# A change to a kernel

A Trainium2 kernel in raw Bass. Each change is traced through the code before it is run; then its result is given, and at the end why.

## The inputs

From the reference program:

~~~python
D_MODEL = 2048
BATCH = 1
SEQ = 256
DEPTH = 2
CHUNK = 64
N_MIXERS = 2
N_A = (DEPTH + N_MIXERS - 1) // N_MIXERS
N_B = DEPTH // N_MIXERS
NORM_EPS = 1e-6
SGU_BLOCK = 128
SGU_WIDTH = 2 * D_MODEL
SGU_GROUPS = 16
SGU_GROUP_DIM = SGU_WIDTH // SGU_GROUPS
MLA_HEADS = 16
Q_LORA_RANK = 448
KV_LORA_RANK = 512
QK_NOPE_DIM = 128
QK_ROPE_DIM = 64
V_HEAD_DIM = 128
MLA_WIDTH = MLA_HEADS * V_HEAD_DIM
ROPE_THETA = 10000.0
Q_BLOCK = 128
DEPTH_2 = 1
HG_HEADS = 8
HG_KDIM = 128
HG_VDIM = 128
HG_QF = HG_HEADS * HG_KDIM
HG_WIDTH = HG_HEADS * HG_VDIM
HG_CHUNK = 64
AT_HEADS = 16
AT_KV_HEADS = 2
AT_HEAD_DIM = 64
AT_GROUP = AT_HEADS // AT_KV_HEADS
AT_WIDTH = AT_HEADS * AT_HEAD_DIM
AT_KV_WIDTH = AT_KV_HEADS * AT_HEAD_DIM
WINDOW = 128
BLOCK = 128
D_FF = 4 * D_MODEL
EPS = 1e-6
SPLIT_SIZES = (HG_QF, HG_QF, HG_WIDTH, HG_WIDTH, AT_WIDTH, AT_KV_WIDTH, AT_KV_WIDTH, D_MODEL, D_MODEL)
D_IN = sum(SPLIT_SIZES)
_drawn_inputs = setup_inputs
def setup_inputs(seed=0):
    out = dict(first_inputs(seed))
    for name, value in second_inputs(seed + 1).items():
        if name != "x":
            out[name + "_2"] = value
    return out
def setup_inputs(seed=0):
    import zlib
    import numpy as np
    out = dict(_drawn_inputs(seed))
    spreads = {}
    factors = {'ada_b': 2.765,
     'sgu_norm_g': 5.411,
     'sgu_b_s': 4.506,
     'mla_q_norm_g': 7.779,
     'mla_kv_norm_g': 3.465,
     'q_norm_2': 3.831,
     'k_norm_2': 5.216,
     'sinks_2': 27.317}
    for name, (base, spread) in spreads.items():
        noise = np.random.default_rng([zlib.crc32(name.encode()), seed]).standard_normal(out[name].shape)
        drawn = base * np.exp(spread * noise) if base else spread * noise
        out[name] = __import__('jax').numpy.asarray(drawn.astype(out[name].dtype))
    for name, factor in factors.items():
        out[name] = (out[name] * factor).astype(out[name].dtype)
    return out
~~~

## The kernel

This version passes the check below. Parts that the changes do not touch are left out, as marked.

~~~python
from collections import namedtuple
from contextlib import ExitStack, contextmanager
import concourse.bass as bass
import numpy as np
from concourse import mybir
ALU = mybir.AluOpType
ACT = mybir.ActivationFunctionType
F32 = mybir.dt.float32
F32R = mybir.dt.float32r
BF16 = mybir.dt.bfloat16
U32 = mybir.dt.uint32
AX = mybir.AxisListType.X
P = 128
T = 2
S = 256
D = 2048
KT = D // P
W2 = 4096
NB = 512
# ... lines 20 to 28 left out
C_ID, C_TRI, C_ROPE, C_MASK, C_DIST, C_SLOPE, C_SIN, C_EVEN, C_END = 0, 128, 256, 512, 896, 1280, 1296, 1552, 1554
# ... lines 30 to 53 left out
    def __init__(self, base=0):
        self.base, self.each, self.turn = base, 0, None
    def at(self, more=0):
# ... lines 57 to 61 left out
        self.raw, self.chunk, self.acc, self.stg, self.tg, self.ada, self.nrm, self.dv, self.ac, self.po, self.head, self.swa, self.hg, self.sq, self.kept, self.bsq, self.sums, self.read = self.by.values()
@contextmanager
def turns(eng, n, n_turns, **each):
    start = {k: c.base for k, c in n.by.items()}
    with eng.Fori(0, n_turns) as i:
# ... lines 67 to 71 left out
    for k, c in n.by.items():
        c.turn, c.base = None, start[k] + n_turns * c.each
# ... lines 74 to 81 left out
LAST_BANKS = 0
# ... lines 83 to 118 left out
FFN_UNITS = tuple(("out", 0, p) for p in range(2)) + tuple((kind, c - (kind == "down"), p) for c in range(4) for kind in ("up", "down")[:1 + (0 < c < 3)] for p in range(2)) + tuple(
# ... lines 120 to 129 left out
Place = namedtuple("Place", "slot landed half part frees pair item")
def ffn_plan():
# ... lines 132 to 135 left out
    for kind, c, b in FFN_UNITS:
        chunks, slabs = (BLOCK_CHUNKS, BLOCK_SLABS) if kind == "last" else (PAIR_CHUNKS, PAIR_SLABS)
# ... lines 138 to 141 left out
        for s in slabs:
            k = slot[s] = min(held, key=held.get)
            loads.append((k, RAWS + held[k] + 1, kind, c, b, s))
# ... lines 145 to 147 left out
        for i, ((s, k), name) in enumerate(zip(chunks, names)):
            mixed = s in "ab"
            places[FFN_CHUNK + len(places)] = Place(slot[name], landed[name], k if mixed else None, None if mixed else k % 2,
                                                    last[name] == i, pairs, None if kind == "last" else i)
        freed += len(slabs)
        pairs += kind != "last"
    return loads, places
FFN_LOADS, FFN_PLACES = ffn_plan()
def last_reads():
# ... lines 157 to 162 left out
    return reads + [(True, q + 1) for q in sorted(FFN_PLACES) if FFN_PLACES[q].frees]
LAST_READS = last_reads()
def build(nc, d, out):
    ctx = ExitStack()
    with ctx:
        def sb(name, shape, dt=F32):
            return ctx.enter_context(nc.sbuf_tensor(name, shape, dt))
        def sem(name):
            return ctx.enter_context(nc.semaphore(name))
        cst = sb("cst", [P, C_END])
        va, vb = sb("va", [P, A_ROWS]), sb("vb", [P, B_ROWS])
        mod = sb("mod", [P, 2, 48])
# ... lines 175 to 180 stand in the diff
        bss = sb("bss", [P, T, 4])
        xss = sb("xss", [P, T, 4])
        early = sb("early", [P, 1])
        cnt = sb("cnt", [P, T, 8, 6])
        agg, nmr = sb("agg", [P, 2 * T]), sb("nmr", [P, T])
        tick = sb("tick", [P, 1])
        a_hi = ctx.enter_context(nc.sbuf_tensor("a_hi", [P, KT, S], F32R, align_bytes=2 * CW))
        a_lo = ctx.enter_context(nc.sbuf_tensor("a_lo", [P, KT, S], F32R, align_bytes=2 * CW))
        hi = ctx.enter_context(nc.sbuf_tensor("hi", [P, CHUNKS, CW], F32R, align_bytes=2 * CW))
        lo = ctx.enter_context(nc.sbuf_tensor("lo", [P, CHUNKS, CW], F32R, align_bytes=2 * CW))
        x = sb("x", [P, T, D])
        v = sb("v", [P, T, W2])
# ... lines 193 to 196 left out
        raw = sb("raw", [P, RAWS, 2 * CW])
        stage = sb("stage", [P, T, NB])
        tf = sb("tf", [P, 2, NB])
        acc, acc_s, acc_b = sb("acc", [P, NB]), sb("acc_s", [P, NB]), sb("acc_b", [P, NB])
        with nc.sbuf_tensor("ws", [P, 16, P], F32) as ws, nc.sbuf_tensor("wt", [P, 16, P], F32) as wt, \
                nc.sbuf_tensor("gain", [P, W2], F32) as gain:
            xt = gain[:, :].rearrange("p (k s) -> p k s", k=KT)
# ... lines 204 to 222 left out
        b_hi = ctx.enter_context(nc.sbuf_tensor("b_hi", [P, KT, S], F32R, align_bytes=2 * CW))
        b_lo = ctx.enter_context(nc.sbuf_tensor("b_lo", [P, KT, S], F32R, align_bytes=2 * CW))
# ... lines 225 to 227 left out
        grow = v[:, 0, 0:D]
# ... lines 229 to 243 left out
        ident = cst[:, C_ID:C_ID + P]
        tri = cst[:, C_TRI:C_TRI + P]
        ps = ctx.enter_context(nc.psum_tensor("ps", [P, 8, NB], F32))
        landed = [sem(f"raw_landed{k}") for k in range(RAWS)]
        hi_ready, lo_ready, chunk_used = (sem(k) for k in ("hi_ready", "lo_ready", "chunk_used"))
        acc_free, stage_free = sem("acc_free"), sem("stage_free")
        small_landed, x_landed, gain_landed, rows_landed = (sem(k) for k in ("small_landed", "x_landed", "gain_landed", "rows_landed"))
        set_up = sem("set_up")
        vec_turned, vec_kept, cond_ready = sem("vec_turned"), sem("vec_kept"), sem("cond_ready")
        ada_read, ada_acc, ada_summed, ada_kept = sem("ada_read"), sem("ada_acc"), sem("ada_summed"), sem("ada_kept")
# ... lines 254 to 260 stand in the diff
            sem(k) for k in ("m_qn_kept", "m_kn_kept", "m_v_kept", "m_roped", "m_scored", "m_maxed", "m_exped", "m_turned", "m_ptk", "m_pv", "m_rcp", "m_out"))
        y_ready = sem("y_ready")
        q_cur, w_scored, w_maxed, w_exped, w_turned, w_ptk, w_pv, w_rcp, w_out = (
            sem(k) for k in ("q_cur", "w_scored", "w_maxed", "w_exped", "w_turned", "w_ptk", "w_pv", "w_rcp", "w_out"))
        h_in, h_fg, h_log, h_turned, h_cumk, h_diff, h_exp, h_prod, h_amm, h_am, h_ktk, h_upd, h_st, h_om, h_sq, h_v1, h_sd1, h_done = (
            sem(f"h_{k}") for k in ("in", "fg", "log", "turned", "cumk", "diff", "exp", "prod", "amm", "am", "ktk", "upd", "st", "om", "sq", "v1", "sd1", "done"))
        q_ss, q_sd, q_normed, q_turned, q_kept = (sem(k) for k in ("q_ss", "q_sd", "q_normed", "q_turned", "q_kept"))
# ... lines 268 to 273 stand in the diff
        wt_zero, h_a_zero = sem("wt_zero"), sem("h_a_zero")
        lb_ready = sem("lb_ready")
        w_mixed, x_mixed, x_mixed_hi, x_mixed_lo, p1_kept, up_relu = (
            sem(k) for k in ("w_mixed", "x_mixed", "x_mixed_hi", "x_mixed_lo", "p1_kept", "up_relu"))
# ... lines 278 to 297 left out
        def sp_pairs(sp, n, w, col, n_turns, k0=0, slabs=4, ada=None):
            for i in range(n_turns):
# ... lines 300 to 303 left out
        def _(sp):
# ... lines 305 to 359 left out
            def head_parts(kind, i, e):
                if kind == "q":
# ... lines 362 to 367 left out
                if kind == "z":
# ... lines 369 to 371 left out
                c0 = 0 if kind == "k" else P
# ... lines 373 to 469 left out
        def act_pairs(act, n, n_turns, dst, func=ACT.Copy, raws=8, last=False):
# ... lines 471 to 494 left out
        def act_pairs_squared(act, n, dst, src, raws=8):
            with turns(act, n, 2, raw=raws, chunk=16, acc=4, stg=0 if dst else 4, bsq=4) as i:
                for b in range(2):
                    cols = bass.ds(i * (2 * NB) + b * NB, NB)
# ... lines 499 to 509 left out
        def act_block_squared(act, n, b):
            cols = slice(b * NB, (b + 1) * NB)
# ... lines 512 to 518 left out
        def act_squares(act, n, src, ready=None):
            for t in range(T):
                if ready is not None:
                    act.wait_ge(x_updated, ready + t + 1)
# ... lines 523 to 561 left out
        def act_x_square(act, n, t, b, updated):
            act.wait_ge(x_updated, updated)
# ... lines 564 to 566 left out
        def act_pair(act, n, i, t, p, layer, rounds_only=False):
# ... lines 568 to 619 left out
        def _(act):
# ... lines 621 to 624 left out
            nc.scalar.activation(cond[:, :], va[:, A_C:A_C + KT], ACT.Silu).then_inc(cond_ready, 1)
# ... lines 626 to 660 left out
            for p in range(PHASES):
                for j in range(PHASE_W):
# ... lines 663 to 665 left out
                    if p < 3 and j == 9:
                        modulated(p + 1)
                        if p == 2:
                            act.dma_start(gain[:, :], d["sgu_norm_g"][0].partition_broadcast(P)).then_inc(gain_landed, 16)
                    if p == 1 and j < 4:
                        place, name = [(rows[:, 0:128], "hg_norm_2"), (rows[:, 128:192], "q_norm_2"), (rows[:, 192:256], "k_norm_2"),
                                       (rows[:, 256:272], "sinks_2")][j]
                        act.dma_start(place, d[name][0].partition_broadcast(P)).then_inc(rows_landed, 16)
# ... lines 674 to 782 left out
            act.dma_start(lb, d["lb_logits_2"][0].partition_broadcast(P)).then_inc(rows_landed, 16)
# ... lines 784 to 839 left out
            banks = n.acc.base // 2 % 2
# ... lines 841 to 1057 left out
        def ada_keep(dve, n, layer, col, bank=7, at=0):
            dve.wait_ge(ada_summed, n.ada.at(1))
            nc.vector.tensor_copy(mod[:, layer, bass.ds(col, 4)], ps[:, bank, at:at + 4]).then_inc(ada_kept, 1)
# ... lines 1061 to 1118 left out
        def dve_pairs(dve, n, n_turns, raws=8, stats=None, ada=None):
            add = dict(raw=raws, chunk=16, acc=4, ada=1 if ada else 0, read=16 if ada else 0, sums=1 if ada else 0)
            with turns(dve, n, n_turns, **add) as i:
# ... lines 1122 to 1132 left out
        def dve_blocks_turning(dve, n, hi_to, lo_to, ada=None):
# ... lines 1134 to 1142 left out
        def layer_in(dve, n, layer):
            then(dve, n, nc.vector.scalar_tensor_tensor(
                out=hscale[:, :], in0=mod[:, layer, 16:32], scalar=1.0, in1=va[:, A_PRE + 16 * layer:A_PRE + 16 * layer + 16],
                op0=ALU.add, op1=ALU.mult))
            dve_split_modulated(dve, n, 8, a_hi, a_lo, scale=lambda k: hscale[:, k:k + 1], shift=lambda k: mod[:, layer, k:k + 1])
        def layer_out(dve, n, layer):
            blocks_norm(dve, n)
            for t in range(T):
                dve.wait_ge(y_gated, 8 * layer + 5 + t)
                nc.vector.scalar_tensor_tensor(out=x[:, t, :], in0=y[:, t, :], scalar=rstd[:, t:t + 1], in1=x[:, t, :],
                                               op0=ALU.mult, op1=ALU.add).then_inc(x_updated, 1)
        def dve_tile_ss(dve, n, t, squares):
            then(dve, n, nc.vector.tensor_reduce(ss[:, t:t + 1], squares[:, t:t + 1, :], AX, ALU.add))
            nc.vector.tensor_scalar(var[:, t:t + 1], ss[:, t:t + 1], 1.0 / D, EPS, ALU.mult, ALU.add).then_inc(n_var, 1)
        def dve_tile_rstd(dve, n, t):
            dve.wait_ge(n_sd, n.nrm.base + 1)
# ... lines 1159 to 1166 stand in the diff
            nc.vector.scalar_tensor_tensor(out=x[:, t, at], in0=y[:, t, at], scalar=rstd[:, t:t + 1], in1=x[:, t, at],
                                           op0=ALU.mult, op1=ALU.add).then_inc(x_updated, 1)
        def dve_x_normal(dve, t, b):
            at = slice(b * NB, (b + 1) * NB)
            nc.vector.tensor_scalar(y[:, t, at], x[:, t, at], rstd[:, t:t + 1], None, ALU.mult).then_inc(n_out, 1)
        def dve_modulated(dve, n, i, t, p, layer, ahead):
            dve.wait_ge(t_turned, n.tg.base + ahead + 1)
            dve.wait_ge(t_kept, n.kept.base + i)
            for e in range(2):
                k = 2 * p + e
                ins = nc.vector.tensor_scalar(turned_x[:, i % 4, e, :], ps[:, 4 + i % 4, e * P:(e + 1) * P],
                                              hscale[:, k:k + 1], mod[:, layer, k:k + 1], ALU.mult, ALU.add)
            ins.then_inc(t_kept, 1)
        def dve_pair(dve, n, i, t, p, layer):
            dve.wait_ge(t_hi, n.tg.base + 1)
            to = slice(t * P, (t + 1) * P)
            if layer is None:
# ... lines 1184 to 1188 left out
            else:
                ks = slice(2 * p, 2 * p + 2)
# ... lines 1191 to 1226 left out
        def dve_sums(dve, n, x2):
            then(dve, n, nc.vector.tensor_tensor(sums, x2[0][:, 0:4, :].bitcast(F32), x2[1][:, 0:4, :].bitcast(F32), ALU.add))
# ... lines 1229 to 1231 left out
            then(dve, n, nc.vector.tensor_tensor(a11, a11, a22, ALU.subtract))
            nc.vector.tensor_tensor(a12, a12, a11, ALU.subtract).then_inc(x_mixed, 1)
        def dve_sums_lo(dve, k, x_set):
# ... lines 1235 to 1242 stand in the diff
        @block.vector
        def _(dve):
            n = Counts()
# ... lines 1246 to 1264 left out
            def modulated(p):
                dve.wait_ge(ada_kept, 1 + n.ada.base)
                k4, c4 = slice(4 * p, 4 * p + 4), slice(16 + 4 * p, 20 + 4 * p)
# ... lines 1268 to 1359 left out
            dve_pairs(dve, n, 2, 12, ada=(1, 8))
            then(dve, n, nc.vector.tensor_tensor(mod[:, 0, 32:48], mod[:, 0, 32:48], vb[:, B_ADA + 32:B_ADA + 48], ALU.add))
# ... lines 1362 to 1368 stand in the diff
                if b == 1:
                    ada_keep(dve, n, 1, 24)
# ... lines 1371 to 1376 left out
            dve.wait_ge(ada_kept, 1 + n.ada.base)
            then(dve, n, nc.vector.tensor_tensor(mod[:, 1, 0:32], mod[:, 1, 0:32], vb[:, B_ADA + 48:B_ADA + 80], ALU.add))
            nc.vector.scalar_tensor_tensor(out=hscale[:, :], in0=mod[:, 1, 16:32], scalar=1.0, in1=va[:, A_PRE + 16:A_PRE + 32],
                                           op0=ALU.add, op1=ALU.mult).then_inc(scales, 1)
# ... lines 1381 to 1387 stand in the diff
                if b == 3:
                    dve.wait_ge(acc_free, n.acc.base + 4)
# ... lines 1390 to 1395 left out
            dve.wait_ge(block_sq, 2 + n.bsq.base)
            dve_tile_rstd(dve, n, 0)
# ... lines 1398 to 1404 stand in the diff
            dve_x_update(dve, 1, 1)
            dve_modulated(dve, n, 2, *PAIRS[2], 1, 1)
# ... lines 1407 to 1446 left out
            def rotate(bank, c0, to, signal):
                first, second, sin = slice(0, 64), slice(64, P), slice(C_SIN, C_SIN + S)
# ... lines 1449 to 1528 left out
            dve.wait_ge(ada_kept, 1 + n.ada.base)
# ... lines 1530 to 1544 left out
            for k in range(4):
                piece = slice(k * S, (k + 1) * S)
# ... lines 1547 to 1553 left out
            dve_steps(dve, n, 8)
            banks = (n.acc.base + 6) // 2 % 2
            n.acc.base += 6
# ... lines 1557 to 1563 stand in the diff
                if b == 3:
                    dve.wait_ge(acc_free, n.acc.base + 5)
                dve_x_update(dve, 0, b)
# ... lines 1567 to 1572 left out
            dve_tile_rstd(dve, n, 0)
            normal = lambda t, *blocks: [dve_x_normal(dve, t, b) for b in blocks]
            pairs = lambda *which: [dve_pair(dve, n, i, *TILE_PAIRS[i], None) for i in which]
# ... lines 1576 to 1582 stand in the diff
            pairs(0, 1)
            dve_x_update(dve, 1, 2)
            dve.wait_ge(acc_free, n.acc.base + 6)
# ... lines 1586 to 1611 left out
            def head_norms(k):
# ... lines 1613 to 1615 left out
                for t in range(T):
                    yh = y[:, t, 64 * h0:64 * h1].rearrange("p (h c) -> p h c", c=64)
                    ins = nc.vector.tensor_tensor(yh, yh, nrm[:, 2, t, h0:h1].unsqueeze(2).broadcast_to([P, h1 - h0, 64]), ALU.mult)
                then(dve, n, ins)
                for t in range(T):
                    yh = y[:, t, 64 * h0:64 * h1].rearrange("p (h c) -> p h c", c=64)
                    if k:
                        ins = nc.vector.tensor_tensor(yh, yh, rows[:, 128:192].unsqueeze(1).broadcast_to([P, 8, 64]), ALU.mult)
                    else:
                        for e in range(2):
                            nc.vector.tensor_tensor(kdup[:, t, :, e * 64:(e + 1) * 64], yh,
                                                    rows[:, 192:256].unsqueeze(1).broadcast_to([P, 2, 64]), ALU.mult)
                        ins = nc.vector.tensor_copy(v_at[:, t, :], y[:, t, 1152:1280])
                ins.then_inc(q_normed, 1)
            def heads_kept(first, last):
                for g in range(first, last):
# ... lines 1632 to 1635 left out
                    else:
                        for e in range(2):
                            r = slice(64 * e, 64 * e + 64)
# ... lines 1639 to 1657 left out
            def mixed_turn(half, i, first=False, last=False):
# ... lines 1659 to 1682 left out
                for k, at in ((0, 31), (1, 63)):
                    ins = nc.vector.tensor_tensor(h_d[:, k, :].rearrange("p (c s) -> p c s", s=64), cum,
                                                  cum[:, :, at:at + 1].broadcast_to([P, 4, 64]), ALU.subtract)
# ... lines 1686 to 1774 left out
            banks = LAST_BANKS
            dve.wait_ge(stage_free, 2 + STAGED - 8)
            for t, c0, c1 in ((0, 0, NB), (1, 0, NB // 2), (1, NB // 2, NB)):
# ... lines 1778 to 1781 left out
                at = slice(D - NB + c0, D - NB + c1)
                nc.vector.tensor_tensor(x[:, t, at], x[:, t, at], ps[:, banks + t, c0:c1], ALU.add).then_inc(x_done, 1)
# ... lines 1784 to 1790 left out
        def pool_pairs(pool, n, n_turns, op):
            with turns(pool, n, n_turns, acc=4, stg=4) as i:
# ... lines 1793 to 1797 left out
        def _(pool):
# ... lines 1799 to 1802 left out
            for first in (ada_kept, m_pv, h_done, w_scored):
# ... lines 1804 to 1827 left out
            for b in range(4):
                c = slice(b * NB, (b + 1) * NB)
# ... lines 1830 to 1836 left out
                    tt(v[:, t, c], v[:, t, c], y[:, t, c], ALU.mult).then_inc(vu_done, 1)
                pool.wait_ge(vu_done, 2 * b + 2)
                pool_take(pool, n, lambda t: tt(v[:, t, c], v[:, t, c], stage[:, t, :], ALU.mult))
# ... lines 1840 to 1855 stand in the diff
            for g in range(4):
                pool.wait_ge(acc_free, n.acc.at(6))
                pool.wait_ge(m_out, 2 + 8 * (g + 1))
                for t in range(T):
                    o = v[:, t, D + g * NB:D + (g + 1) * NB]
# ... lines 1861 to 1869 stand in the diff
            for e in range(2):
                pool.wait_ge(h_a_zero, 1 + e)
                nc.gpsimd.memset(kt_all[64 * e:64 * e + 64, :, 1 - e, :], 0.0).then_inc(h_a_zero, 1)
            pool.wait_ge(h_a_zero, 3)
            pool.wait_ge(lb_ready, 1)
            for half in range(2):
                pool.wait_ge(q_kept, (3, 5)[half])
                with turns(pool, n, 4, swa=2, hg=1, po=1, acc=4) as i:
# ... lines 1878 to 1880 left out
                    cols = bass.ds(i * P + half * 512, P)
                    wide = lambda a: a.unsqueeze(1).broadcast_to([P, T, P])
                    pool.wait_ge(h_in, 3 * n.hg.at() + 1)
                    tt(h_f[:, :, :], h_f[:, :, :], wide(oml[:, cols]), ALU.mult).then_inc(po_step, 1)
                    n.po.base += 1
                    pool.wait_ge(po_step, n.po.at())
                    tt(h_f[:, :, :], h_f[:, :, :], wide(lb[:, cols]), ALU.add).then_inc(h_fg, 1)
                    pool.wait_ge(h_fg, n.hg.at(1))
                    tt(h_k[:, :, :], ones[:, :].unsqueeze(1).broadcast_to([P, T, P]), h_f[:, :, :], ALU.subtract).then_inc(h_kf, 1)
# ... lines 1890 to 1893 left out
            for b in range(4):
                c, e = slice(b * NB, (b + 1) * NB), slice(D + b * NB, D + (b + 1) * NB)
# ... lines 1896 to 1898 left out
                for t in range(T):
                    tt(v[:, t, c], v[:, t, c], v[:, t, e], ALU.add).then_inc(y_ready, 1)
# ... lines 1901 to 1913 left out
            for b in range(3):
                pool_take(pool, n, lambda t: add_x(t, lambda base: slice(b * NB, (b + 1) * NB)))
# ... lines 1916 to 1924 left out
        def pe_chunk(pe, n, x2, s, k0, kts, width, first, last):
            c = n.chunk.base % CHUNKS
            pe.wait_ge(hi_ready, n.chunk.at(1))
            for t in range(T):
                for j in range(kts):
                    w = slice(j * (CW // kts), j * (CW // kts) + width)
                    for x, begins in ((x2[0], first and j == 0), (x2[1], False)):
                        nc.tensor.matmul(ps[:, 2 * s + t, 0:width], x[:, k0 + j, t * P:(t + 1) * P], hi[:, c, w], start=begins, stop=False)
            pe.wait_ge(lo_ready, n.chunk.at(1))
            for t in range(T):
                for j in range(kts):
                    w = slice(j * (CW // kts), j * (CW // kts) + width)
                    ins = nc.tensor.matmul(ps[:, 2 * s + t, 0:width], x2[0][:, k0 + j, t * P:(t + 1) * P], lo[:, c, w],
# ... lines 1938 to 1940 left out
        def pe_block(pe, n, x2, kts=KT, k0=0, step=2, width=NB, extra=None, place=lambda k: k, ends=True):
            pe.wait_ge(acc_free, n.acc.at(2))
            s = n.acc.base // 2 % 2
            for c in range(kts // step):
                pe_chunk(pe, n, x2, s, place(k0 + c * step), step, width, c == 0, ends and (c + 1) * step == kts)
                if extra and c in extra:
                    extra[c]()
            n.acc.base += 2
        def pe_mixed(pe, n, bank, left, begins, ends):
            c = n.chunk.base % CHUNKS
            parts = [slice(j * NB, (j + 1) * NB) for j in range(2)]
# ... lines 1952 to 1960 left out
        def pe_mixed_pair(pe, n, x2, x_set, k, between=None):
            pair = FFN_PLACES[n.chunk.base].pair
            b11, b21, b5, b6, b12 = MIX_BANKS[pair]
            own = lambda k, t: lambda j: tuple(a[:, k + j, t * P:(t + 1) * P] for a in x2)
# ... lines 1965 to 1971 left out
            pe_chunk(pe, n, x2, b12 // 2, 4, 2, NB, True, False)
# ... lines 1973 to 1976 left out
            pe_chunk(pe, n, x2, b12 // 2, 6, 2, NB, False, False)
            then_between(3)
            pe_mixed(pe, n, b6, summed(0, 0), True, True)
            pe_chunk(pe, n, x2, b12 // 2, 8, 2, NB, False, False)
# ... lines 1981 to 1983 left out
            pe_chunk(pe, n, x2, b12 // 2, 10, 2, NB, False, False)
# ... lines 1985 to 1987 left out
            pe_chunk(pe, n, x2, b12 // 2, 12, 2, NB, False, False)
            pe_mixed(pe, n, b12, summed(2, 0), False, False)
            then_between(10)
            pe_chunk(pe, n, x2, b12 // 2, 14, 2, NB, False, True)
            pe_mixed(pe, n, b21, own(2, 1), True, False)
            for q in range(6):
                pe_chunk(pe, n, x2, b11 // 2, 4 + 2 * q, 2, NB, False, q == 5)
                then_between(13 + q)
            n.acc.base += 4
        def pe_ada(pe, n, acc=acc, bank=7, at=0):
            pe.wait_ge(ada_acc, n.ada.at(1))
            pe.wait_ge(ada_kept, n.ada.at(1))
            for q in range(4):
# ... lines 2001 to 2014 stand in the diff
                    pe.wait_ge(t_kept, n.kept.base - 1)
                elif g >= 2:
                    pe.wait_ge(t_lo, n.tg.base - 1)
                n.kept.base += int(modulated)
                for e in range(2):
                    for t in range(T):
                        a = src(t, 2 * g + e)
                        ins = nc.tensor.transpose(ps[0:w, 4 + n.tg.base % 2, e * S + t * P:e * S + (t + 1) * P], a, ident)
# ... lines 2023 to 2026 left out
        def pe_group(pe, n, src, g, sem, count, bank=4):
            pe.wait_ge(sem, count)
            pe.wait_ge(t_lo, n.tg.base - 1)
            for e in range(2):
                for t in range(T):
                    ins = nc.tensor.transpose(ps[:, bank + n.tg.base % 2, e * S + t * P:e * S + (t + 1) * P], src(t, 2 * g + e), ident)
            ins.then_inc(t_turned, 1)
            n.tg.base += 1
        def pe_blocks_turning(pe, n, x2, src, ready, ada=False, stays=False, more=False):
            for b in range(4):
                def group(e, b=b):
# ... lines 2038 to 2041 left out
                    for e2 in range(2):
                        for t in range(T):
                            ins = nc.tensor.transpose(ps[:, 4 + n.tg.base % 2, e2 * S + t * P:e2 * S + (t + 1) * P], src(t, 2 * g + e2), ident)
                    ins.then_inc(t_turned, 1)
                    n.tg.base += 1
                extra = {2: lambda: group(0), 5: lambda: group(1)}
                if ada and (b % 2 or more and b):
                    extra[6] = lambda: pe_ada(pe, n)
                pe_block(pe, n, x2, extra=extra, ends=not (stays and b == 3))
            pe.wait_ge(t_lo, n.tg.base)
        def pe_tile_chunk(pe, n, x2, s, k0, kts, width, t, ahead, begins, ends):
            c = (n.chunk.base + ahead) % CHUNKS
            out_ = ps[:, 2 * s + t, 0:width]
            rows_ = slice(t * P, (t + 1) * P)
            parts = [slice(j * (CW // kts), j * (CW // kts) + width) for j in range(kts)]
            pe.wait_ge(hi_ready, n.chunk.at(ahead + 1))
            for j, w in enumerate(parts):
                nc.tensor.matmul(out_, x2[0][:, k0 + j, rows_], hi[:, c, w], start=begins and j == 0, stop=False)
                nc.tensor.matmul(out_, x2[1][:, k0 + j, rows_], hi[:, c, w], start=False, stop=False)
            pe.wait_ge(lo_ready, n.chunk.at(ahead + 1))
            for j, w in enumerate(parts):
                ins = nc.tensor.matmul(out_, x2[0][:, k0 + j, rows_], lo[:, c, w], start=False, stop=ends and j == kts - 1)
            return ins
        def pe_by_tiles(pe, n, x2, s, places, kts=2, width=NB, begins=False, ends=False, tells=False, before=None):
            for t in range(T):
                for c, k0 in enumerate(places):
                    if before and (t, c) in before:
                        before[t, c]()
                    ins = pe_tile_chunk(pe, n, x2, s, k0, kts, width, t, c, begins and c == 0, ends and c == 3)
# ... lines 2071 to 2075 left out
        def pe_pair(pe, n, i, t, p, normal, free, freed):
            pe.wait_ge(n_out, normal)
            if i >= 4:
                pe.wait_ge(free, freed + i - 3)
            for e in range(2):
                k = 2 * p + e
# ... lines 2082 to 2093 stand in the diff
        def _(pe):
            n = Counts()
            mm = nc.tensor.matmul
# ... lines 2097 to 2102 left out
            for g in range(8):
                if g >= 2:
                    pe.wait_ge(xt_kept, g - 1)
                for k in range(2 * g, 2 * g + 2):
                    for t in range(T):
                        ins = nc.tensor.transpose(ps[:, 3 + g % 2, k % 2 * S + t * P:k % 2 * S + (t + 1) * P], y[:, t, k * P:(k + 1) * P], ident)
                ins.then_inc(t_turned, 1)
            def unread(bank, k):
                for _ in range(k):
                    mm(ps[:, bank, 0:P], ident, ident, start=True, stop=True)
            pe_ada(pe, n)
            pe_ada(pe, n, acc_s)
            unread(0, 10)
            pe.wait_ge(xt_kept, 8)
            for p in range(PHASES):
# ... lines 2118 to 2120 left out
                for j in range(PHASE_W):
                    pe_block(pe, n, A, kts=4, k0=4 * p)
                    if j == 3 or p < 3 and j == 7:
                        pe_ada(pe, n, acc if j == 3 else acc_s)
                    if p == 1 and j % 2 == 0 and j < 8:
# ... lines 2126 to 2130 left out
                        for e in range(4):
                            ins = nc.tensor.transpose(ps[:, 4, e * P:(e + 1) * P], ws[:, 4 * q + e, :], ident)
# ... lines 2133 to 2144 left out
            for b in range(4):
                extra = {1: lambda: spatial(b), 4: lambda: spatial(4 + b)}
                if b % 2:
                    extra[6] = lambda: pe_ada(pe, n)
                pe_block(pe, n, A, extra=extra)
            pe.wait_ge(vm_act, 8)
            pe.wait_ge(vm_vec, 8)
# ... lines 2152 to 2161 stand in the diff
                    pe_chunk(pe, n, A, s, 2 * c, 2, NB, c == 0, c == 7)
                    if extra and c in extra:
                        extra[c]()
# ... lines 2165 to 2171 stand in the diff
            for c in range(4):
                pe_chunk(pe, n, A, 1, 2 * c, 2, NB, False, False)
            pe_by_tiles(pe, n, A, 1, range(8, 16, 2), ends=True, tells=True, before={(1, 0): columns})
# ... lines 2175 to 2200 left out
            pe_block(pe, n, A, width=448, extra={5: lambda: latent(2, cols(v, D + 448))})
            for c in range(2):
                pe.wait_ge(lo_ready, n.chunk.at(1))
                k = n.chunk.base % CHUNKS
                for j in range(8):
                    w = slice(j * P, (j + 1) * P)
# ... lines 2207 to 2210 left out
            def keys(g):
# ... lines 2212 to 2215 left out
                for j in range(4):
                    for k in range(4):
                        w = slice(k % 2 * NB + j * P, k % 2 * NB + (j + 1) * P)
# ... lines 2219 to 2226 left out
            def query(h):
# ... lines 2228 to 2232 left out
                for q, o in ((0, ps[:, 4, 0:S]), (P, ps[:, 4, S:2 * S]))[:step // P]:
                    for k in range(4):
                        w = slice(k * step + q, k * step + q + P)
# ... lines 2236 to 2242 left out
            def scores(h):
# ... lines 2244 to 2246 left out
                if h % 4 == 0:
                    pe.wait_ge(ada_kept, n.ada.at(1))
                kn, kr = m_kn[:, h % 4 * S:(h % 4 + 1) * S], (m_kr, m_kr_odd)[h % 2]
                for o, q, k1 in ((ps[:, 6, 0:P], slice(0, P), P), (ps[:, 6, P:3 * P], slice(P, S), S)):
# ... lines 2251 to 2253 left out
            def turn(h):
                pe.wait_ge(m_exped, 2 * (h + 1))
                for k in range(3):
                    ins = nc.tensor.transpose(ps[:, 7, k * P:(k + 1) * P], m_s[:, k * P:(k + 1) * P], ident)
# ... lines 2258 to 2266 left out
            heads_y = lambda g, bank=0: pe_group(pe, n, cols(v, D), g, y_ready, 2 * (g // 2 + 1), bank)
# ... lines 2268 to 2274 left out
            for h in range(HEADS - 1):
# ... lines 2276 to 2287 left out
                if ends:
                    n.acc.base += 2
                    pe_ada(pe, n, bank=6, at=384)
# ... lines 2291 to 2297 left out
            pe.wait_ge(t_lo, n.tg.base)
            def last_values():
                values(HEADS - 1)
# ... lines 2301 to 2308 stand in the diff
                pe_block(pe, n, B, place=turned_place)
            pe.wait_ge(acc_free, n.acc.at(2))
            banks = n.acc.base // 2 % 2
            for c in range(4):
                pe_chunk(pe, n, B, banks, turned_place(2 * c), 2, NB, c == 0, False)
            pe_by_tiles(pe, n, B, banks, [turned_place(k) for k in range(8, 16, 2)], ends=True, tells=True)
# ... lines 2315 to 2320 left out
            pe_by_tiles(pe, n, A, 1 - banks, range(0, 16, 4), kts=4, width=256, begins=True, ends=True, before={
# ... lines 2322 to 2326 left out
            def heads_turned(first, last):
                pe.wait_ge(q_normed, 2 if first == 0 else 3)
                for g in range(first, last):
                    for e in range(2):
                        for t in range(T):
                            a = y[:, t, (2 * g - 2 + e) * P:(2 * g - 1 + e) * P] if g else kdup[:, t, e, :]
                            ins = nc.tensor.transpose(ps[:, 4 + (g if g < 3 else 2 + g % 2), e * S + t * P:e * S + (t + 1) * P], a, ident)
                    ins.then_inc(q_turned, 1)
            pe_block(pe, n, A)
            pe_block(pe, n, A, extra={5: lambda: heads_turned(0, 3)})
            pe.wait_ge(q_kept, 3)
            pe.wait_ge(h_a_zero, 3)
            def turned_head(g, src):
                for e in range(2):
                    for t in range(T):
                        ins = nc.tensor.transpose(ps[:, 4 + g % 4, e * S + t * P:e * S + (t + 1) * P], src(t, 2 * (g % 4) + e), ident)
                ins.then_inc(t_turned, 1)
                n.tg.base += 1
            def all_heads_turned():
                pe.wait_ge(h_done, 1 + 8)
                for g in range(4):
                    turned_head(g, cols(y))
            def mixed_turn(half, last=False):
# ... lines 2350 to 2355 left out
                def w_turn():
                    pe.wait_ge(w_exped, 3 * n.swa.at() + 2)
                    for k in range(3):
                        ins = nc.tensor.transpose(ps[:, 5, k * P:(k + 1) * P], swa_s[:, k * P:(k + 1) * P], ident)
# ... lines 2360 to 2368 left out
                pe_block(pe, n, A, extra={0: lambda: w_scores(0), 2: w_turn, 3: lambda: (w_scores(1), w_values()),
                                          5: w_turn, 6: w_values})
                def h_turns():
# ... lines 2372 to 2374 left out
                    for a, c0 in ((h_q, 0), (h_k, S)):
                        for t in range(T):
                            nc.tensor.transpose(ps[:, 4, c0 + t * P:c0 + (t + 1) * P], a[:, t, :], ident)
# ... lines 2378 to 2380 left out
                def h_pairs():
                    pe.wait_ge(h_prod, n.hg.at(1))
                    for t in range(T):
                        q = slice(t * P, (t + 1) * P)
                        mm(ps[:, 6, q], h_e[:, 1, q], h_e[:, 0, q], start=True, stop=True)
                    for t in range(T):
                        ins = nc.tensor.transpose(ps[:, 7, t * P:(t + 1) * P], h_e[:, 3, t * P:(t + 1) * P], ident)
                    ins.then_inc(h_amm, 1)
                def h_states():
                    pe.wait_ge(h_ktk, n.hg.at(1))
                    pe.wait_ge(h_am, n.hg.at(1))
                    for o, t, j in ((ps[:, 7, 256:384], 0, 0), (ps[:, 6, 256:384], 0, 1), (ps[:, 7, 384:512], 1, 0)):
                        r = slice(64 * j, 64 * j + 64)
# ... lines 2394 to 2405 left out
                extra = {1: h_turns, 3: h_pairs, 4: h_states, 5: h_outputs}
                if last:
                    extra[6] = all_heads_turned
                pe_block(pe, n, A, extra=extra)
# ... lines 2410 to 2418 left out
            def attention_turned(g):
                pe.wait_ge(w_out, 2 + 32)
                pe.wait_ge(t_lo, heads0 + g - 3)
                turned_head(g, cols(y, 1024))
# ... lines 2423 to 2462 left out
            banks = n.acc.base // 2 % 2
# ... lines 2464 to 2485 left out
~~~

## The check

Each version is built for the chip and then run in the instruction-level simulator with its race detector on. The run must end, and the outputs must be finite and agree with the reference within bounds. A version can fail by a data race, a semaphore race, a deadlock, NaN or inf, wrong values, a read of memory that it has not written, or a refusal by the build. The simulator fills memory that was never written with NaN and refuses most reads of bytes that still belong to an earlier tile.

## Change 1, to the kernel above

~~~diff
--- before.py
+++ after.py
@@ -175,6 +175,8 @@
         cond = sb("cond", [P, KT])
         hscale = sb("hscale", [P, KT])
         gpost = sb("gpost", [P, KT])
+        gate_t = sb("gate_t", [KT, P])
+        gate_out = nc.dram_tensor("gate_out", (2, KT, P), F32, kind="Internal").ap()
         ones = sb("ones", [P, 1])
         rows = sb("rows", [P, 272])
         ss, var, sd, rstd = (sb(k, [P, T]) for k in ("ss", "var", "sd", "rstd"))
@@ -254,7 +256,7 @@
         t_turned, t_kept, t_hi, t_lo = (sem(k) for k in ("t_turned", "t_kept", "t_hi", "t_lo"))
         n_ss, n_var, n_sd, n_rstd, n_out = (sem(k) for k in ("n_ss", "n_var", "n_sd", "n_rstd", "n_out"))
         v_ready, ln_done, sp_turned, sp_kept, sp_mixed, vm_act, vm_vec = (sem(k) for k in ("v_ready", "ln_done", "sp_turned", "sp_kept", "sp_mixed", "vm_act", "vm_vec"))
-        gain_cols, gate_rows, x_updated = sem("gain_cols"), sem("gate_rows"), sem("x_updated")
+        gain_cols, gate_turned, x_updated = sem("gain_cols"), sem("gate_turned"), sem("x_updated")
         dv_step, po_step = sem("dv_step"), sem("po_step")
         c_ready, kr_kept = sem("c_ready"), sem("kr_kept")
         m_qn_kept, m_kn_kept, m_v_kept, m_roped, m_scored, m_maxed, m_exped, m_turned, m_ptk, m_pv, m_rcp, m_out = (
@@ -268,6 +270,7 @@
         stored, ws_landed, ln_scaled = sem("stored"), sem("ws_landed"), sem("ln_scaled")
         vu_done = sem("vu_done")
         block_sq, gate_kept, y_gated = sem("block_sq"), sem("gate_kept"), sem("y_gated")
+        gate_written, gate_landed = sem("gate_written"), sem("gate_landed")
         half_done, x_done = sem("half_done"), sem("x_done")
         xt_kept, rounded, scales, centred = sem("xt_kept"), sem("rounded"), sem("scales"), sem("centred")
         lb_diff, lb_exp, h_gn, h_kf = (sem(k) for k in ("lb_diff", "lb_exp", "h_gn", "h_kf"))
@@ -1159,8 +1162,9 @@
             nc.vector.reciprocal(rstd[:, t:t + 1], sd[:, t:t + 1]).then_inc(n_rstd, 1)
             n.nrm.base += 1
             dve.wait_ge(n_rstd, n.nrm.base)
-        def dve_tile_gated(dve, t, s, frees):
+        def dve_tile_gated(dve, layer, t, s, frees):
             last = slice(D - NB, D)
+            dve.wait_ge(gate_landed, 16 * (layer + 1))
             nc.vector.tensor_tensor(y[:, t, last], ps[:, 2 * s + t, :], grow[:, last], ALU.mult).then_inc(acc_free, frees)
         def dve_x_update(dve, t, b):
             at = slice(b * NB, (b + 1) * NB)
@@ -1235,8 +1239,8 @@
             dve.wait_ge(x_mixed_hi, k)
             nc.vector.tensor_tensor(sum_lo[:, x_set, :, :], sums, sum_hi[:, x_set, :, :].bitcast(F32), ALU.subtract).then_inc(x_mixed_lo, 1)
         def keep_gate(dve, layer):
-            dve.wait_ge(gate_rows, layer + 1)
-            nc.vector.tensor_copy(grow, ps[:, 4:8, :].rearrange("p a b -> p (a b)")).then_inc(gate_kept, 1)
+            dve.wait_ge(gate_turned, layer + 1)
+            nc.vector.tensor_copy(gate_t[:, :], ps[0:KT, 7, S:S + P]).then_inc(gate_kept, 1)
         def gate_cols(dve, n, layer):
             nc.vector.tensor_tensor(gpost[:, :], mod[:, layer, 32:48], va[:, A_POST + 16 * layer:A_POST + 16 * layer + 16],
                                     ALU.mult).then_inc(gain_cols, 1)
@@ -1362,7 +1366,6 @@
             gate_cols(dve, n, 0)
             dve_blocks_turning(dve, n, a_hi, a_lo, ada=lambda j: (1, 16 + 4 * j))
             keep_gate(dve, 0)
-            dve.wait_ge(gate_kept, 1)
             for b in range(3):
                 dve_steps(dve, n, 8, ada=True)
                 n.acc.base += 2
@@ -1381,7 +1384,7 @@
             n.bsq.base += 7
             dve.wait_ge(block_sq, 2 + n.bsq.base)
             dve_tile_ss(dve, n, 0, bss)
-            dve_tile_gated(dve, 0, 1, 2)
+            dve_tile_gated(dve, 0, 0, 1, 2)
             dve_tile_rstd(dve, n, 0)
             dve.wait_ge(y_gated, 6)
             for b in range(4):
@@ -1398,7 +1401,7 @@
             for b in range(2):
                 dve_x_normal(dve, 0, b)
             dve_tile_ss(dve, n, 1, bss)
-            dve_tile_gated(dve, 1, 1, 2)
+            dve_tile_gated(dve, 0, 1, 1, 2)
             dve_tile_rstd(dve, n, 1)
             dve_x_update(dve, 1, 0)
             dve_pair(dve, n, 0, *PAIRS[0], 1)
@@ -1557,7 +1560,7 @@
             n.bsq.base += 7
             dve.wait_ge(block_sq, 2 + n.bsq.base)
             dve_tile_ss(dve, n, 0, bss)
-            dve_tile_gated(dve, 0, banks, 1)
+            dve_tile_gated(dve, 1, 0, banks, 1)
             dve_tile_rstd(dve, n, 0)
             dve.wait_ge(y_gated, 12)
             for b in range(4):
@@ -1576,7 +1579,7 @@
             normal(0, 0, 1)
             dve_tile_ss(dve, n, 1, bss)
             normal(0, 2, 3)
-            dve_tile_gated(dve, 1, banks, 1)
+            dve_tile_gated(dve, 1, 1, banks, 1)
             dve_tile_rstd(dve, n, 1)
             dve_x_update(dve, 1, 0)
             dve_x_update(dve, 1, 1)
@@ -1840,16 +1843,22 @@
             for k in range(2):
                 pool_pairs(pool, n, 2, lambda t, at: tt(v[:, t, at(D)], v[:, t, at(D)], stage[:, t, :], ALU.mult))
             n.acc.base += 6
-            def gate(n, cols):
+            def spread_gate(layer):
+                pool.wait_ge(gate_kept, layer + 1)
+                pool.dma_start(gate_out[layer], gate_t[:, :]).then_inc(gate_written, 16)
+                pool.wait_ge(gate_written, 16 * (layer + 1))
+                pool.dma_start(grow, gate_out[layer].rearrange("k c -> (k c)").partition_broadcast(P)).then_inc(gate_landed, 16)
+            def gate(n, layer, cols):
+                pool.wait_ge(gate_landed, 16 * (layer + 1))
                 pool.wait_ge(block_sq, n.bsq.at(4))
                 for t in range(T):
                     tt(y[:, t, cols()], y[:, t, cols()], v[:, 0, cols()], ALU.mult).then_inc(y_gated, 1)
                 n.bsq.base += 2
-            pool.wait_ge(gate_kept, 1)
+            spread_gate(0)
             for b in range(3):
                 at = slice(b * NB, (b + 1) * NB)
                 pool_take(pool, n, lambda t: tt(y[:, t, at], y[:, t, at], stage[:, t, :], ALU.add))
-                gate(n, lambda: at)
+                gate(n, 0, lambda: at)
             n.bsq.base += 2
             n.acc.base += 4
             n.acc.base += 4
@@ -1861,9 +1870,10 @@
                     tt(o, o, v[:, t, g * NB:(g + 1) * NB], ALU.mult).then_inc(y_ready, 1)
                 n.acc.base += 2
             n.acc.base += 8 + 6
-            pool.wait_ge(gate_kept, 2)
+            pool.wait_ge(y_ready, 8)
+            spread_gate(1)
             for b in range(3):
-                gate(n, lambda: slice(b * NB, (b + 1) * NB))
+                gate(n, 1, lambda: slice(b * NB, (b + 1) * NB))
             n.bsq.base += 2
             pool.wait_ge(q_turned, 1)
             nc.gpsimd.memset(h_a[:, :, :], 0.0).then_inc(h_a_zero, 1)
@@ -2001,14 +2011,10 @@
                 ins = nc.tensor.matmul(ps[:, bank, at + q:at + q + 1], acc[:, q * P:(q + 1) * P], ones[:, :], start=True, stop=True)
             ins.then_inc(ada_summed, 1)
             n.ada.base += 1
-        def pe_pairs(pe, n, x2, n_turns, ada=False, gate=False):
-            def columns():
-                if gate:
-                    pe.wait_ge(gate_kept, 1)
-                pe_ada(pe, n)
+        def pe_pairs(pe, n, x2, n_turns, ada=False):
             with turns(pe, n, n_turns, chunk=16, acc=4, ada=int(ada)):
                 pe_block(pe, n, x2)
-                pe_block(pe, n, x2, extra={6: columns} if ada else None)
+                pe_block(pe, n, x2, extra={6: lambda: pe_ada(pe, n)} if ada else None)
         def pe_turn(pe, n, groups, src, w=P, modulated=False, wait=True):
             for g in range(groups):
                 if g >= 2 and modulated:
@@ -2082,12 +2088,11 @@
                 ins = nc.tensor.transpose(ps[:, 4 + i % 4, e * P:(e + 1) * P], y[:, t, k * P:(k + 1) * P], ident)
             ins.then_inc(t_turned, 1)
             n.tg.base += 1
-        def pe_gate_rows(pe, layer):
+        def pe_gate_turned(pe, layer):
             pe.wait_ge(gain_cols, layer + 1)
-            for k in range(KT):
-                ins = nc.tensor.matmul(ps[:, 4 + k // 4, k % 4 * P:(k % 4 + 1) * P], gpost[:, k:k + 1].broadcast_to([P, P]), ident,
-                                       start=True, stop=True)
-            ins.then_inc(gate_rows, 1)
+            if layer:
+                pe.wait_ge(gate_kept, layer)
+            nc.tensor.transpose(ps[0:KT, 7, S:S + P], gpost[:, :], ident).then_inc(gate_turned, 1)
         def cols(buf, k0=0):
             return lambda t, k: buf[:, t, k0 + k * P:k0 + (k + 1) * P]
         @block.tensor
@@ -2152,10 +2157,8 @@
             pe_blocks_turning(pe, n, A, cols(v), PARTIAL, ada=True, more=True)
             pe_pairs(pe, n, A, 2, ada=True)
             pe_blocks_turning(pe, n, B, cols(v, D), PARTIAL + 16, ada=True, stays=True)
-            pe.wait_ge(ada_kept, 1 + n.ada.base)
-            pe_gate_rows(pe, 0)
+            pe_gate_turned(pe, 0)
             def columns():
-                pe.wait_ge(gate_kept, 1)
                 pe_ada(pe, n)
             def block_in(s, extra=None):
                 for c in range(8):
@@ -2165,7 +2168,6 @@
                 n.acc.base += 2
             pe.wait_ge(acc_free, n.acc.at(2))
             block_in(0)
-            pe.wait_ge(gate_kept, 1)
             block_in(2, {6: columns})
             pe.wait_ge(acc_free, n.acc.at())
             block_in(0)
@@ -2301,8 +2303,7 @@
                 pe_ada(pe, n, bank=6, at=384)
             def last_turned():
                 pe.wait_ge(t_lo, n.tg.base)
-                pe.wait_ge(ada_kept, 1 + n.ada.base)
-                pe_gate_rows(pe, 1)
+                pe_gate_turned(pe, 1)
             pe_block(pe, n, B, place=turned_place, extra={0: lambda: turn(HEADS - 1), 1: last_values, 3: lambda: heads_y(6, 4),
                                                           4: lambda: heads_y(7, 4), 5: last_turned})
             for b in range(1, 3):
~~~

### Trace

1. Hunks in order.
- Allocations: new SBUF `gate_t` [16,128] F32 and DRAM `gate_out` (2,16,128).
- Semaphores: `gate_rows` becomes `gate_turned`; `gate_written` and `gate_landed` are new.
- `dve_tile_gated` takes a layer and waits `gate_landed` >= 16*(layer+1). Four call sites are updated.
- `keep_gate` copies `ps[0:16, 7, 256:384]` into `gate_t` instead of banks 4..7 into `grow`.
- DVE loses its own `gate_kept` wait.
- Pool gains `spread_gate`, made of two DMAs, and waits in `gate`.
- Pool also gains `pool.wait_ge(y_ready, 8)` before the second spread.
- `pe_pairs` loses its unused `gate` option.
- `pe_gate_rows`, 16 matmuls over banks 4..7, becomes `pe_gate_turned`, one transpose into bank 7.
- PE loses the `ada_kept` wait before gate 0, the `gate_kept` wait in `columns`, the one before `block_in(2, ...)`, and the `ada_kept` wait in `last_turned`.

2. Operands. `gpost` is [128,16] and a transpose with `ident` gives [16,128], which is 512 bytes per partition in one bank. All operands are fp32. The copy out of PSUM on DVE is legal, and Pool touches only SBUF and DRAM. `gate_t` flattened is k*128+c, the column order of the old rows: column k of `gpost` landed at bank 4+k//4, offset k%4*128, which is also k*128 flat. The values agree. `gate_t` takes 512 bytes per partition of SBUF, and the total cannot be formed from the printed lines.

3. DMA chain for layer 0. DVE increments `gate_kept` to 1 on the copy. Pool waits 1, writes `gate_out[0]`, waits `gate_written` 16, then reads it into `grow`, giving `gate_landed` 16. The Trainium skill says only the full count shows that the data landed, and both dependent steps wait for it. For layer 1 the values are 2, 32 and 32. The second pair is issued long after the first pair was waited for in `gate(n, 0, ...)`, so no mixed counts arise.

4. Can DVE overwrite `gate_t` for layer 1 while the first DMA still reads it? `dve_tile_gated(dve, 0, 0, 1, 2)` waits `gate_landed` 16, which follows Pool's wait for `gate_written` 16. The layer-1 copy comes later on DVE. That order holds.

5. `grow` is `v[:, 0, 0:D]`. In layer 1 Pool reads `v[:, t, g*NB:(g+1)*NB]` in the product that increments `y_ready`, 4 groups by 2 tiles, 8 in all. The new `y_ready` >= 8 wait orders those reads before the DMA write. In layer 0 the PE transposes of `v` precede `pe_gate_turned(pe, 0)` on PE, and the DMA follows `gate_turned`, then `gate_kept`. The printed readers, `gate` and `dve_tile_gated`, both wait `gate_landed`.

6. Does a cycle appear? Pool's spread 1 needs `gate_kept` 2, from `gate_turned` 2, from PE's `last_turned` in the first output block. PE gets there after `heads_y(7, 4)`, which needs `y_ready` 8. Pool has already issued those products. PE's new `gate_kept` >= 1 wait in layer 1 is long met. No cycle is visible.

7. Removed `gate_kept` wait before `block_in(2, {6: columns})`. It writes `2*2+0` = bank 4 and bank 5. The gate no longer lies there. Earlier turned groups in banks 4 and 5 were consumed by `pe.wait_ge(t_lo, n.tg.base)` at the end of `pe_blocks_turning`. This removal is sound.

8. Removed `gate_kept` wait in `columns`. `pe_ada` writes `ps[:, 7, 0:4]` while DVE's `keep_gate` reads bank 7. `pe_ada` first waits `ada_acc` for the next unit. That accumulation appears to be made by `dve_steps(dve, n, 8, ada=True)`, which DVE runs after `keep_gate(dve, 0)`. The body of `dve_steps` is left out, but by this order the copy is finished before the wait passes. No conflict follows from the printed lines.

9. Removed `pe.wait_ge(ada_kept, 1 + n.ada.base)` before gate 0. In `pe_blocks_turning(pe, n, B, ..., ada=True, stays=True)`, `more` is False, so `pe_ada` runs at b=1 and b=3, at chunk 6. At b=3 it writes `ps[:, 7, 0:4]` on all partitions and raises `ada_summed`. DVE then executes `ada_keep` with the default bank 7: `tensor_copy(mod[...], ps[:, bank, at:at + 4]).then_inc(ada_kept, 1)`. PE goes on with chunk 7 and the `t_lo` wait, then `pe_gate_turned(pe, 0)` writes `ps[0:16, 7, 256:384]`. Do the columns keep them apart? The bytes are disjoint, but the bank and quadrant 0 are the same. The Trainium skill's PSUM page says that a TensorE write and a VectorE access in the same bank and quadrant collide even at disjoint columns.

10. Does anything still printed order these two?
- `gain_cols` >= 1 comes from `gate_cols(dve, n, 0)`, which DVE issues before `dve_blocks_turning`, hence before the keep.
- `if layer:` skips the `gate_kept` wait for layer 0.
- `t_lo` at its final value concerns the group turned at chunk 5, before the `pe_ada` at chunk 6. DVE can finish it without `ada_summed` having risen.
- Chunk 7's `lo_ready` concerns a staged chunk that DVE may supply ahead.

The body of `dve_blocks_turning` is left out. Only if it did the last keep before the last `t_lo` would an order remain. The chunk order 5 then 6 points the other way.

11. Does the kernel elsewhere treat disjoint columns of a bank as unsafe? `scores(h)` writes `ps[:, 6, 0:384]`, the column sums there lie at bank 6 offset 384, and `scores` waits `ada_kept` at h%4==0. That wait guards bank sharing, not bytes. It is the same kind as the removed one.

12. Layer 1, `last_turned`. The nearby `pe_ada` calls use bank=6, at=384, and the new write is in bank 7, so the `ada_kept` wait is not needed. `turn(HEADS - 1)` used bank 7, columns 0:384. `heads_y(7, 4)` waits `y_ready` 8, and Pool reached that through `m_out` of the last heads, so the bank's contents have been consumed. Later pair transposes into bank 7 wait `n_out`, which DVE raises after `keep_gate(1)`. This side closes.

13. Weighing. Values, DMA counts and the reuse of `grow` hold. The weak place is layer 0: the gate transpose into bank 7 beside DVE's last `ada_keep` read of bank 7, with its only explicit order removed. The forecast is a data race of the PSUM bank kind. The hidden order inside `dve_blocks_turning` is the main way it could still pass.

Verdict before the run: it fails with a data race (chance of passing: 35 in 100).

### Result

The version failed with a data race.

~~~text
PsumBankConflict: PSUM bank conflict (core 0): DVE READ(ps) and the earlier PE WRITE(ps) both use PSUM bank 7, partitions 0-31, and nothing orders them: the earlier instruction is PE instruction #2917 and engine DVE is only synchronized with PE instructions through #2904.
Prior Instruction I-14340 :  PE Matmult wait:S[gain_cols]>=1 out=[dt.float32@ps_set+3840:[[4096, 16], [1, 128]]] in=[dt.float32@cst_set:[[1554, 128], [1, 128]], dt.float32@gpost_set:[[16, 128], [1, 16]]] start_tensor_calc=True stop_tensor_calc=True is_transpose=True tile_size=(128, 32) tile_position=(0, 0)  update:S[gate_turned]++1
Current Instruction I-6901 : DVE TensorCopy wait:S[ada_summed]>=18 out=[dt.float32@mod_set+68:[[96, 128], [1, 4]]] in=[dt.float32@ps_set+3584:[[4096, 128], [1, 4]]]  update:S[ada_kept]++1
~~~

## Trying a fix

Step 9 found it. `ps_set+3840` is bank 7 column 256, the transpose, instruction #2917; `ps_set+3584` is column 0, the `ada_keep` read waiting `ada_summed` >= 18. DVE's read must finish before PE writes, so the deleted `ada_kept` wait, 19 here, must return before `pe_gate_turned(pe, 0)`.

~~~diff
--- before.py
+++ after.py
@@ -2158,4 +2158,5 @@
             pe_pairs(pe, n, A, 2, ada=True)
             pe_blocks_turning(pe, n, B, cols(v, D), PARTIAL + 16, ada=True, stays=True)
+            pe.wait_ge(ada_kept, 1 + n.ada.base)
             pe_gate_turned(pe, 0)
             def columns():
~~~

The wait puts the column-sum read before the gate transpose. Its count is the one the passing version used at this place, so a deadlock is unlikely. Layer 1 has its sums in bank 6 and does not need it. What remains is a fault hidden by this one: the dropped `gate_kept` wait in `columns`, which rests on `ada_acc`, or the new DMA writes into `grow`. Both look ordered by the printed lines. Chance of passing: 82 in 100.

The patched version passed the check.

The passing run confirms that the restored `ada_kept` wait closes this conflict; the patched version was not run on a chip. The patch cures the fault: the transpose now waits for the last column-sum copy. It takes back one line that the change had deleted. The gate's DMA path and the other removed waits stay as changed, and no printed line shows another place to mend.

## Why change 1 failed

The deciding rule is on the Trainium skill's PSUM page: a TensorE write and a VectorE read of one bank and quadrant need an order even at different columns. Before the change the `ada_kept` wait ahead of the gate matmuls, whose rows also filled this bank, gave that order.

A chip could be harmed: by that page an overlap raises `PSUM_COLLISION`, and colliding reads mostly return wrong data, here `mod`. Whether the two would overlap in time was not run.

The trace in hindsight. The forecast was right. Steps 9 and 10 decided it. The result settles the doubt left in step 10 about the omitted body of `dve_blocks_turning`: its last keep is not ordered before the transpose.

Step 8 rested on the left-out body of `dve_steps`; the patched version keeps that removal and passes. Step 12's order for the layer-1 bank was argued partly through omitted lines; the patched version keeps layer 1 in bank 7, at columns 256 to 383, without the `ada_kept` wait, and passes in the simulator. No second fault showed.

To carry over. When a PSUM result moves to another bank or shrinks within it and a wait is removed with the change, list every other engine's access to the bank and quadrant that it now writes, at any column, and find the wait, or the chain of waits, that orders each against the new write.
